# A change to a kernel

A Trainium2 kernel in raw Bass. Each change is traced through the code before it is run; then its result is given, and at the end why.

## The inputs

From the reference program:

~~~python
D_MODEL = 1024
BATCH = 1
SEQ = 512
DEPTH = 1
GDN_HEADS = 8
GDN_DK = 128
GDN_DV = 128
GDN_CONV = 4
CHUNK = 64
SC_WIDTH = D_MODEL
SC_CONV = 3
D_FF_RAW = (8 * D_MODEL + 2) // 3
D_FF = (D_FF_RAW + 255) // 256 * 256
EPS = 1e-6
N_MOD = 6
QK_W = GDN_HEADS * GDN_DK
V_W = GDN_HEADS * GDN_DV
QKV_W = 2 * QK_W + V_W
Q_OFF = 0
K_OFF = Q_OFF + QK_W
V_OFF = K_OFF + QK_W
Z_OFF = V_OFF + V_W
A_OFF = Z_OFF + V_W
BETA_OFF = A_OFF + GDN_HEADS
SCB_OFF = BETA_OFF + GDN_HEADS
SCC_OFF = SCB_OFF + SC_WIDTH
SCX_OFF = SCC_OFF + SC_WIDTH
GA_OFF = SCX_OFF + SC_WIDTH
GB_OFF = GA_OFF + D_MODEL
IN_COLS = GB_OFF + D_MODEL
DEPTH_2 = 2
N_MIXERS = 4
NORM_EPS = 1e-6
ROPE_THETA = 10000.0
HEAD_DIM = 64
NEG_INF = -1e30
POOL_WINDOWS = (2, 4, 8, 16)
POOL_GROUP = D_MODEL // len(POOL_WINDOWS)
DIFF_HEADS = D_MODEL // (2 * HEAD_DIM)
DIFF_SUBLN_EPS = 1e-5
Q_BLOCK = 128
LRU_WIDTH = D_MODEL
LRU_BLOCKS = D_MODEL // HEAD_DIM
LRU_BLOCK_DIM = LRU_WIDTH // LRU_BLOCKS
LRU_CONV = 4
def setup_inputs(seed=0):
    out = dict(first_inputs(seed))
    for name, value in second_inputs(seed + 1).items():
        if name != "x":
            out[name + "_2"] = value
    return out
def setup_inputs(seed=0):
    import zlib
    import numpy as np
    out = dict(_drawn_inputs(seed))
    spreads = {}
    factors = {'norm1_w': 6.455,
     'gdn_norm_w': 64.0,
     'norm2_w': 64.0,
     'diff_lam_q1_2': 4.619,
     'diff_lam_k1_2': 3.298,
     'diff_lam_k2_2': 2.911,
     'ffn_conv_b_2': 4.737,
     'gdn_a_log': 3.138}
    for name, (base, spread) in spreads.items():
        noise = np.random.default_rng([zlib.crc32(name.encode()), seed]).standard_normal(out[name].shape)
        drawn = base * np.exp(spread * noise) if base else spread * noise
        out[name] = jnp.asarray(drawn.astype(out[name].dtype))
    for name, factor in factors.items():
        out[name] = (out[name] * factor).astype(out[name].dtype)
    return out
~~~

## The kernel

This version passes the check below. Parts that the changes do not touch are left out, as marked.

~~~python
from contextlib import ExitStack
import numpy as np
import concourse.bass as bass
from concourse import mybir
F32, F32R, I32 = mybir.dt.float32, mybir.dt.float32r, mybir.dt.int32
ALU = mybir.AluOpType
ACT = mybir.ActivationFunctionType
AX_X = mybir.AxisListType.X
MULT, ADD, SUB = ALU.mult, ALU.add, ALU.subtract
P = 128
T = 512
D = 1024
KD = D // P
NC = T // P
H = 8
FF = 2816
KF = FF // P
UPS = KF // 2
RING = 4
WINDOWS = (2, 4, 8, 16)
EDGE = WINDOWS[-1] // 2
LEVELS = 6
EPS = 1e-6
SUBLN_EPS = 1e-5
LAM_INIT = 0.8 - 0.6 * float(np.exp(-0.3))
Q0, K0, V0, Z0 = 0, D, 2 * D, 3 * D
AB0 = 4 * D
SCB0 = AB0 + 2 * H
SCC0, SCX0 = SCB0 + D, SCB0 + 2 * D
GA0, GB0 = SCB0 + 3 * D, SCB0 + 4 * D
SH1, SC1, G1, SH2, SC2, G2, SHF, SCF = range(0, 64, 8)
V_BADA, V_BADAF, V_N1, V_N2, V_NF, V_C, V_MIX, V_PSC, V_FIN = 0, 48, 64, 72, 80, 88, 96, 112, 120
V_CONV, V_SCONV, V_GNW, V_SUB = 128, 224, 248, 249
V_FCW = (256, 384)
# ... lines 35 to 41 stand in the diff
S_HALF, S_GNW, S_PI2, S_SUB, S_LAM = 0, 1, 2, 3, 4
S_DT = 5
S_MS, S_RSTD, S_KSQ, S_KSS, S_KN = 8, 12, 16, 20, 24
S_EG, S_ELAST, S_ELEFT, S_LEFT, S_OMS, S_ON = 28, 32, 36, 40, 44, 48
S_KB, S_KBEG, S_KDEC, S_G = 52, 56, 60, 64
S_MAX, S_NEG, S_SUM, S_REC, S_L = 16, 20, 24, 28, 32
def constants():
    s, c = np.arange(P)[:, None], np.arange(P)[None, :]
    tile = np.zeros((P, C_COL + 8), np.float32)
# ... lines 51 to 53 left out
    tile[:, C_LOW:C_LOW + P] = np.where(c >= s, 0.0, FORBIDDEN)
    tile[:, C_L1:C_L1 + P] = (s % 2 == 0) & (c == s + 1)
    inv = (np.float32(10000.0) ** (-np.arange(0, 64, 2, dtype=np.float32) / np.float32(64))).astype(np.float32)
# ... lines 57 to 62 stand in the diff
        masks[:, n, :] = (s // (2 * b) == c // (2 * b)) & (s % (2 * b) < b) & (c % (2 * b) >= b)
    t = np.arange(T)
    edges = [w / (np.minimum(t + w // 2, T) - np.maximum(t - w // 2, 0)) for w in WINDOWS]
# ... lines 66 to 68 left out
    def __init__(self, n0, step=0, i=0):
        self.n0, self.step, self.i = n0, step, i
        self.slot, self.raw = n0 % RING, n0 % 2
        self.before = n0 + step * i
        self.loads = n0 // 2 + (step // 2) * i
    def ahead(self):
        return Tile(self.n0 + RING, self.step, self.i)
class Stage:
    def __init__(self, tile0, tiles, base, banks, times):
        self.tile0, self.tiles, self.base, self.banks, self.times = tile0, tiles, base, banks, times
    def tile(self, t, i):
        return Tile(self.tile0 + t, self.tiles, i) if self.times > 1 else Tile(self.tile0 + t)
    def out(self, j, i):
        b = self.banks[j]
        loop = self.banks.count(b) * i if self.times > 1 else 0
        return b, self.base[b] + self.banks[:j].count(b) + loop
    def after_first(self):
        base = [n + self.banks.count(b) for b, n in enumerate(self.base)]
# ... lines 87 to 90 left out
    def stage(self, tiles, banks, times=1):
# ... lines 92 to 97 left out
DVE_STEPS = ["g_col", "kss", "decay_arg", "g_left", "kb", "kb_decay", "lower", "u_pairs", "u0", "q_g", "qk"]
# ... lines 99 to 134 left out
def step(steps, name, h):
    return len(steps) * h + (2 + steps.index(name))
def heads(steps, h):
    return len(steps) * h + 1
def block_kernel(nc, a, out):
    stream = Stream()
    AB = stream.stage(1, [0])
    QKVZ = stream.stage(4, [1, 0, 1, 0])
    HEAD = stream.stage(8, [0, 1] * 4, H - 1)
    LAST = stream.stage(4, [0, 1] * 2)
    GATE_B = stream.stage(4, [0, 1] * 2, 2)
    GATE = stream.stage(8, [0, 1] * 4, 2)
    WO = stream.stage(4, [0, 1, 5, 6], 2)
    UP = [stream.stage(4, [0, 1, 5, 6], UPS)]
    DOWN = [stream.stage(12, [0, 1] * 2, 2)]
    POOLW = stream.stage(2, [0, 1] * 4)
    UP.append(stream.stage(4, [0, 1, 5, 6], UPS))
    DOWN.append(stream.stage(12, [0, 1] * 2, 2))
    ATT_Q = stream.stage(3, [0, 1, 0])
# ... lines 154 to 156 left out
    ATT_WO = stream.stage(1, [0, 1] * 4)
# ... lines 158 to 160 left out
    N_MIX, N_FFN, N_OUT1, N_POOL, N_FFN0, N_ATT, N_FFN1, N_OUT2 = range(8)
    SPLIT_NORMS = (N_MIX, N_FFN, N_FFN0, N_ATT, N_FFN1)
    POOL_SUMS = (N_MIX, N_FFN, N_OUT1, N_ATT, N_OUT2)
    DVE_SUMS = (N_POOL, N_FFN0, N_FFN1)
    SCALED_NORMS = (N_MIX, N_FFN, N_OUT1, N_FFN0, N_ATT, N_FFN1, N_OUT2)
    def split_base(r):
        return KD * SPLIT_NORMS.index(r)
    def scaled_base(r):
        return KD * SCALED_NORMS.index(r)
# ... lines 170 to 174 left out
    with ctx:
# ... lines 176 to 187 left out
        h_hi = sb("h_hi", [P, KD, T], F32R)
        h_lo = sb("h_lo", [P, KD, T], F32R)
        cst = sb("cst", [P, C_COL + 8])
        masks = sb("masks", [P, LEVELS, P])
        vec = sb("vec", [P, 4 * P])
        mod = sb("mod", [P, 64])
        wsc = sb("wsc", [P, 3, KD])
# ... lines 195 to 203 left out
        sq_sum = sb("sq_sum", [P, T])
        sq_tmp = sb("sq_tmp", [P, T])
        tmp = sb("tmp", [P, 6, T])
        wide = place[0]
# ... lines 208 to 213 stand in the diff
        ada0_sum = sb("ada0_sum", [P, 2 * D], at=wide + 18432 + 65536)
        ab_f = sb("ab_f", [P, T], at=wide)
        ab = [sb(f"ab{n}", [P, NC, 2 * H], at=wide + 2048 + 256 * n) for n in range(7)]
# ... lines 217 to 225 left out
        ada_w = sb("ada_w", [P, 2, KD // 2, P], at=work + 2048 * len(names))
# ... lines 227 to 255 left out
        def bank(b):
            return ps[:, b, :]
        def chunks(v):
            return v.rearrange("p (n c) -> p n c", n=NC)
        def part(v, n):
            return v[:, P * n:P * n + P]
# ... lines 262 to 265 left out
        def col4(c):
            return small[:, c:c + NC]
        def dyn(buf, m):
            if isinstance(m, int):
                return buf[:, m]
            return buf[:, bass.ds(m, 1), :].rearrange("p o t -> p (o t)")
        def col(buf, c):
            return buf[:, c:c + 1] if isinstance(c, int) else buf[:, bass.ds(c, 1)]
        def head_cols(tok, c):
            if isinstance(c, int):
                return tok[:, :, c]
            return tok[:, :, bass.ds(c, 1)].rearrange("p n o -> p (n o)")
        def sem(name):
            return ctx.enter_context(nc.semaphore(name))
        w_landed = [sem("w_landed0"), sem("w_landed1")]
        hi_ready, lo_ready = sem("hi_ready"), sem("lo_ready")
        tile_done = sem("tile_done")
        out_used = {b: sem(f"out_used{b}") for b in (0, 1, 5, 6)}
        cst_in, pack_in, x_in, ab_in = sem("cst_in"), sem("pack_in"), sem("x_in"), sem("ab_in")
        ada_in = [sem(f"ada_in{n}") for n in range(4)]
        edges_in, pos_in, lam_in_s, out_done = sem("edges_in"), sem("pos_in"), sem("lam_in_s"), sem("out_done")
        pro_pe, pro_act, pro_dve, pro_pool = sem("pro_pe"), sem("pro_act"), sem("pro_dve"), sem("pro_pool")
        x_even, x_odd = sem("x_even"), sem("x_odd")
        ada0_own, ab_act, ab_dve, ab_pe = sem("ada0_own"), sem("ab_act"), sem("ab_dve"), sem("ab_pe")
# ... lines 290 to 296 stand in the diff
        ada_land = [sem("ada_land0"), sem("ada_land1")]
        ada_own = sem("ada_own")
        sc_split, mixed, mix_hi, mix_lo = sem("sc_split"), sem("mixed"), sem("mix_hi"), sem("mix_lo")
        f_act, f_dve, f_hi, f_lo = sem("f_act"), sem("f_dve"), sem("f_hi"), sem("f_lo")
        pl_dve, pl_pool, pl_hi, pl_lo = sem("pl_dve"), sem("pl_pool"), sem("pl_hi"), sem("pl_lo")
        t_pe, t_dve, t_act, t_pool = sem("t_pe"), sem("t_dve"), sem("t_act"), sem("t_pool")
        rp_pe, rp_act, rp_dve, wo_add = sem("rp_pe"), sem("rp_act"), sem("rp_dve"), sem("wo_add")
        fin_pe, fin_act = sem("fin_pe"), sem("fin_act")
        wo_out, pl_out = sem("wo_out"), sem("pl_out")
        def rows(w):
            return w.rearrange("(k p) c -> p k c", p=P)
        w_in, w_ada, w_ada_f = rows(a["w_in"][0]), rows(a["w_ada"][0]), rows(a["w_ada_f"])
# ... lines 309 to 317 left out
        def double(engine, bufs, n):
            src, dst = bufs[0] if n == 0 else bufs[1 + (n - 1) % 2], bufs[1 + n % 2]
            back, ahead, cut = (1, 0, 1) if n == 0 else (1 << (n - 1), 1 << (n - 1), 1 << n)
            lo, hi = cut, T + 2 * EDGE - cut
# ... lines 322 to 324 left out
        def _(sp):
# ... lines 326 to 367 left out
            for t in range(2):
                tile = POOLW.tile(t, 0)
                sp.wait_ge(lo_ready, tile.before - 1)
                dst = raw[:, tile.raw].rearrange("p (g k e) c -> p (g k) (e c)", g=2, k=2)
# ... lines 372 to 380 left out
            def wo_rows(stage, i, h):
                tile = stage.tile(0, i)
                sp.wait_ge(lo_ready, tile.before - 1)
                sp.dma_start(raw[:, tile.raw], w_ao[bass.ds(h * P, P), :].rearrange("p (m c) -> p m c", c=P))\
                  .then_inc(w_landed[tile.raw], 16)
            for t, which in enumerate((1, 0, 2)):
                load(ATT_0.tile(t, 0), cols(w_qkv, P + which * D))
            with sp.Fori(0, H - 2) as i:
                wo_rows(ATT_H, i, i)
                for t, which in enumerate((1, 0, 2)):
                    load(ATT_H.tile(1 + t, i), cols(w_qkv, i * P + (which * D + 2 * P)))
# ... lines 392 to 397 left out
            sp.wait_ge(out_done, 16 * KD)
        @block.gpsimd
# ... lines 400 to 455 stand in the diff
                    add(w, w, cact[:, 1, 4 * half:4 * half + 4].unsqueeze(2).to_broadcast([P, 4, P]), MULT)
                    add(w[:, 0:2], w[:, 0:2], w[:, 2:4])
                    add(w[:, 0] if half else ada_s[:, j], w[:, 0], w[:, 1])
# ... lines 459 to 465 stand in the diff
                    if n >= 2:
                        pool.wait_ge(g_pe, step(PE_STEPS, f"y{n - 2}", h))
# ... lines 468 to 475 stand in the diff
                nc.gpsimd.tensor_tensor(col4(S_ON), col4(S_OMS), minus_half, ALU.pow).then_inc(g_pool, 1)
# ... lines 477 to 499 stand in the diff
                nc.gpsimd.tensor_tensor(col4(S_ON), col4(S_OMS), minus_half, ALU.pow).then_inc(t_pool, 1)
            def add_projection(stage, i, h):
# ... lines 502 to 507 left out
            with pool.Fori(0, H - 2) as i:
                add_projection(ATT_H, i, i)
                att_head(i + 1)
# ... lines 511 to 517 stand in the diff
            def split(tile):
                if isinstance(tile.before, int) and tile.before >= N_TILES:
                    return
                act.wait_ge(w_landed[tile.raw], 16 * tile.loads + 16)
                if tile.n0 >= RING:
                    act.wait_ge(tile_done, tile.before - 3)
                nc.scalar.activation(w_hi[:, tile.slot], raw[:, tile.raw], ACT.Copy).then_inc(hi_ready, 1)
            def next_tile(stage, t, i):
                tile = stage.tile(t, i)
                split(tile.ahead())
                act.wait_ge(tile_done, tile.before + 1)
                return stage.out(t, i)
            def normed(r, scale, shift):
# ... lines 531 to 557 stand in the diff
            act.dma_start(cst[:], a["const_tile"]).then_inc(cst_in, 16)
            act.dma_start(masks[:], a["const_masks"]).then_inc(cst_in, 16)
# ... lines 560 to 563 left out
            for first, src in ((V_BADA, by_tile(a["b_ada"][0])), (V_BADAF, by_tile(a["b_ada_f"])),
# ... lines 565 to 572 left out
                act.dma_start(pack[first % P:first % P + src.shape[0], first // P, :], src).then_inc(pack_in, 16)
# ... lines 574 to 576 left out
            for m in range(1, KD, 2):
                act.wait_ge(pro_pe, m + 1)
                nc.scalar.activation(x[:, m], bank(m), ACT.Copy).then_inc(x_odd, 1)
            act.wait_ge(pro_dve, 3)
            nc.scalar.activation(cact[:, 0], vec[:, V_C:V_C + KD], ACT.Tanh, scale=0.5).then_inc(pro_act, 1)
# ... lines 582 to 588 stand in the diff
            act.wait_ge(ab_dve, 1)
            nc.scalar.activation(ab[1][:], ab[0][:], ACT.Abs).then_inc(ab_act, 1)
            act.wait_ge(ab_act, 1)
            nc.scalar.activation(ab[1][:], ab[1][:], ACT.Exp, scale=-1.0).then_inc(ab_act, 1)
            act.wait_ge(ab_in, 32)
            nc.scalar.activation(alog[:], alog[:], ACT.Exp).then_inc(ab_act, 1)
            def conv_tap(stage, t, i, n, hh):
                b, before = stage.out(t, i)
                act.wait_ge(tile_done, stage.tile(t, i).before + 1)
                nc.scalar.activation(conv_bufs[n][:], bank(b), ACT.Copy, scale=col(vec, hh + (V_CONV + 72 + 8 * n)))\
                  .then_inc(cv_act, 1)
            def conv_tanh(stage, t, i, n, hh):
                b, before = stage.out(t, i)
                act.wait_ge(out_used[b], before + 1)
                if not (isinstance(hh, int) and hh == 0 and n == 0):
                    act.wait_ge(cv_dve, 10 * hh + 3 * n)
                nc.scalar.activation(gd["th"][:], conv_bufs[n][:], ACT.Tanh, scale=0.5).then_inc(cv_act, 1)
            def z_tile(stage, t, i, hh):
                b, before = stage.out(t, i)
                act.wait_ge(tile_done, stage.tile(t, i).before + 1)
                nc.scalar.activation(gd["z_g"][:], bank(b), ACT.Copy, scale=small[:, S_GNW:S_GNW + 1]).then_inc(cv_act, 1)
                act.wait_ge(cv_dve, 10 * hh + 9)
                nc.scalar.activation(gd["th"][:], bank(b), ACT.Tanh, scale=0.5).then_inc(out_used[b], 1)
# ... lines 612 to 614 left out
            for n in range(3):
                split(QKVZ.tile(n, 0).ahead())
                conv_tap(QKVZ, n, 0, n, 0)
                conv_tanh(QKVZ, n, 0, n, 0)
            split(QKVZ.tile(3, 0).ahead())
            z_tile(QKVZ, 3, 0, 0)
            def head(stage, i, h):
                more = stage is HEAD
                def ahead(t):
                    split(stage.tile(t, i).ahead())
# ... lines 625 to 673 left out
                nc.scalar.activation(gd["dec"][:], bank(3), ACT.Square).then_inc(g_act, 1)
                if more:
# ... lines 676 to 678 left out
                    nc.scalar.activation(dyn(ga_t, h), bank(b), ACT.Tanh, scale=0.5).then_inc(out_used[b], 1)
                after_dve("o_scale")
                nc.scalar.activation(dyn(og_hi, h), gd["low_d"][:], ACT.Copy).then_inc(g_act, 1)
# ... lines 682 to 686 left out
                else:
                    b, before = next_tile(stage, 3, i)
                    nc.scalar.activation(dyn(ga_t, h), bank(b), ACT.Tanh, scale=0.5).then_inc(out_used[b], 1)
            with act.Fori(0, H - 1) as h:
                head(HEAD, h, h)
            head(LAST, 0, H - 1)
            act.wait_ge(out_used[LAST.out(2, 0)[0]], LAST.out(2, 0)[1] + 1)
            act.wait_ge(g_dve, heads(DVE_STEPS, H))
            nc.scalar.activation(sc_hi[:], sc_out[:], ACT.Copy).then_inc(sc_split, 1)
            act.wait_ge(sc_split, 2)
            with act.Fori(0, 2) as i:
                for t in range(4):
                    b, before = next_tile(GATE_B, t, i)
                    nc.scalar.activation(dyn(gb_t, 4 * i + t), bank(b), ACT.Tanh, scale=0.5).then_inc(out_used[b], 1)
            with act.Fori(0, 2) as i:
                for m in range(4):
                    split(GATE.tile(2 * m, i).ahead())
# ... lines 704 to 712 stand in the diff
                nc.scalar.activation(tmp[:, 1], tmp[:, 0], ACT.Abs).then_inc(rp_act, 1)
                act.wait_ge(rp_act, 2)
                nc.scalar.activation(at["cos"][:], tmp[:, 1], ACT.Sin, bias=small[:, S_PI2:S_PI2 + 1], scale=-1.0)\
                  .then_inc(rp_act, 1)
            def feed_forward(f):
                base = 0 if f == 0 else 2 * UPS + 4 * UPS * (f - 1)
                with act.Fori(0, UPS) as i:
                    for j in range(2):
                        b, before = next_tile(UP[f], 2 * j, i)
                        if f == 0:
                            nc.scalar.activation(tmp[:, j], bank(b), ACT.Tanh, scale=0.5).then_inc(f_act, 1)
                        else:
                            nc.scalar.activation(tmp[:, 2 + j], bank(b), ACT.Identity,
                                                 bias=col(vec, 2 * i + (V_FCB + KF * (f - 1) + j)),
                                                 scale=col(vec, 2 * i + (V_FCW[f - 1] + KF + j))).then_inc(f_act, 1)
                            act.wait_ge(out_used[b], before + 1)
                            nc.scalar.activation(tmp[:, j], tmp[:, 2 + j], ACT.Gelu).then_inc(f_act, 1)
                        split(UP[f].tile(2 * j + 1, i).ahead())
                        b, before = UP[f].out(2 * j + 1, i)
                        act.wait_ge(out_used[b], before + 1)
# ... lines 733 to 747 stand in the diff
                act.wait_ge(pl_dve, POOL_STEP[m // 2])
                nc.scalar.activation(p_hi[:, m], pool_d[:, m], ACT.Copy, scale=col(vec, V_MIX + m)).then_inc(pl_hi, 1)
            for m in range(KD):
                b, before = POOLW.out(m, 0)
                act.wait_ge(out_used[b], before + 1)
                square(N_FFN0, m)
            for t in range(2):
                split(POOLW.tile(t, 0).ahead())
            normed_hi(N_FFN0)
# ... lines 757 to 760 left out
            def rope_tile(stage, t, j, i, n, name):
                tile = stage.tile(t, i)
                split(tile.ahead())
# ... lines 764 to 771 left out
                nc.scalar.activation(at[name][:], at["rot"][:], ACT.Copy).then_inc(rp_act, 1)
# ... lines 773 to 788 left out
            def att_head(stage, i, h, wo, nxt):
                t0, j0 = (1, KD) if wo else (0, 0)
                for q in range(NC):
# ... lines 792 to 796 left out
                    for c in range(2):
                        s = 2 * (q % 2) + c
                        e = nc.scalar.activation(prob[:, q % 2, c], bank(2 + s), ACT.Exp, bias=small[:, S_NEG + s:S_NEG + s + 1],
                                                 scale=0.125, accum_out=small[:, S_SUM + s:S_SUM + s + 1])
# ... lines 801 to 828 left out
            for m in range(KD):
                b, before = ATT_WO.out(m, 0)
                act.wait_ge(out_used[b], before + 1)
                square(N_FFN1, m)
            split(ATT_WO.tile(0, 0).ahead())
            normed_hi(N_FFN1)
# ... lines 835 to 838 left out
        def _(dve):
            def split(tile):
                if isinstance(tile.before, int) and tile.before >= N_TILES:
                    return
                dve.wait_ge(hi_ready, tile.before + 1)
                nc.vector.tensor_tensor(w_lo[:, tile.slot], raw[:, tile.raw], w_hi[:, tile.slot].bitcast(F32), SUB)\
                  .then_inc(lo_ready, 1)
            def next_tile(stage, t, i):
                tile = stage.tile(t, i)
                split(tile.ahead())
# ... lines 849 to 884 stand in the diff
                    dve.wait_ge(n_hi, split_base(r) + m + 1)
                    nc.vector.tensor_tensor(h_lo[:, m], tmp[:, 2 + m % 4], h_hi[:, m].bitcast(F32), SUB).then_inc(h_ready, 1)
                for m in range(KD):
                    if m >= 4:
                        if r == N_OUT2:
                            dve.wait_ge(fin_pe, m - 3)
                        else:
                            dve.wait_ge(h_ready, split_base(r) + m - 3)
                    nc.vector.scalar_tensor_tensor(tmp[:, 2 + m % 4], x[:, m], vec[:, gain + m:gain + m + 1], bank(3), MULT, MULT)\
                      .then_inc(n_ht, 1)
                    if r in SPLIT_NORMS and m:
                        lo(m - 1)
                if r in SPLIT_NORMS:
                    lo(KD - 1)
            nc.vector.memset(raw[:], 0.0).then_inc(pro_dve, 1)
            nc.vector.memset(small[:], 0.0).then_inc(pro_dve, 1)
            for m in range(0, KD, 2):
                dve.wait_ge(pro_pe, m + 1)
                nc.vector.tensor_copy(x[:, m], bank(m)).then_inc(x_even, 1)
# ... lines 904 to 917 left out
            for turn, n in enumerate((0, 2, 3)):
                dve.wait_ge(ada_in[n], 16)
                total = ada0_sum[:, T * n:T * n + T]
                for k in range(KD):
                    src = ada0[:, k, T * n:T * n + T]
                    if k == 0:
                        nc.vector.tensor_scalar(total, src, cact[:, 1, k:k + 1], None, MULT).then_inc(ada0_own, 1)
                    else:
                        dve.wait_ge(ada0_own, KD * turn + k)
                        nc.vector.scalar_tensor_tensor(total, src, cact[:, 1, k:k + 1], total, MULT, ADD).then_inc(ada0_own, 1)
                if turn == 1:
                    mean_squares(N_MIX)
            split(Tile(0))
            split(Tile(1))
            dve.wait_ge(pro_pe, 10)
            nc.vector.tensor_tensor(mod[:, 0:16], bank(1)[:, 0:16], vec[:, V_BADA:V_BADA + 16], ADD).then_inc(pro_dve, 1)
# ... lines 934 to 940 stand in the diff
            b, before = next_tile(AB, 0, 0)
            nc.vector.tensor_scalar(ab_f[0:2 * H], bank(b)[0:2 * H], small[0:2 * H, S_DT:S_DT + 1], None, ADD)\
# ... lines 943 to 997 left out
            for n in range(3):
                split(QKVZ.tile(n, 0).ahead())
                conv_taps(QKVZ, n, 0, n, 0)
                conv_silu(n, 0)
            split(QKVZ.tile(3, 0).ahead())
            z_silu(QKVZ, 3, 0, 0)
            def head(stage, i, h):
                more = stage is HEAD
                scx, scb = (4, 5) if more else (1, 2)
                def ahead(t):
                    split(stage.tile(t, i).ahead())
# ... lines 1009 to 1032 left out
                def own(name):
# ... lines 1034 to 1062 left out
                for n in range(NC):
                    qk = nc.vector.scalar_tensor_tensor(part(gd["qk_t"], n), part(bank(6), n), small[:, S_KN + n:S_KN + n + 1],
# ... lines 1065 to 1162 left out
            with dve.Fori(0, 2) as i:
                for t in range(4):
                    split(GATE_B.tile(t, i).ahead())
# ... lines 1166 to 1181 left out
            with dve.Fori(0, 2) as i:
                for t in range(4):
                    b, before = WO.out(t, i)
                    tile = WO.tile(t, i)
                    xm = dyn(x, 4 * i + t)
# ... lines 1187 to 1205 left out
            def feed_forward(f):
                base = 0 if f == 0 else 2 * UPS + 4 * UPS * (f - 1)
                own = 2 * UPS * (f - 1)
                with dve.Fori(0, UPS) as i:
                    for j in range(2):
# ... lines 1211 to 1227 left out
                        else:
                            dve.wait_ge(f_act, 4 * i + (base + 2 * j + 2))
                            nc.vector.tensor_tensor(gu, tmp[:, j], bank(bu), MULT).then_inc(out_used[bu], 1)
# ... lines 1231 to 1233 left out
                def down(i):
                    for m in range(4):
                        for c in range(2):
                            split(DOWN[f].tile(3 * m + c, i).ahead())
                        last = DOWN[f].tile(3 * m + 2, i)
                        dve.wait_ge(tile_done, last.before + 1)
                        b, before = DOWN[f].out(m, i)
                        xm = dyn(x, 4 * i + m)
                        if f == 0:
                            nc.vector.scalar_tensor_tensor(xm, bank(b), col(mod, 4 * i + (G2 + m)), xm, MULT, ADD)\
                              .then_inc(out_used[b], 1)
                        else:
                            nc.vector.tensor_tensor(xm, xm, bank(b), ADD).then_inc(out_used[b], 1)
                        split(last.ahead())
# ... lines 1248 to 1250 left out
                    down(0)
                    down(1)
# ... lines 1253 to 1259 stand in the diff
            nc.vector.tensor_copy(pos_f[32:33], pos_i[0:1]).then_inc(rp_dve, 1)
            nc.vector.memset(win[0][:], 0.0).then_inc(pl_dve, 1)
            token_factor(N_POOL)
# ... lines 1263 to 1265 left out
            inside = slice(EDGE, EDGE + T)
# ... lines 1267 to 1270 left out
            def less_centre(bufs, group, count):
# ... lines 1272 to 1276 left out
                nc.vector.scalar_tensor_tensor(pool_d[:, 2 * group:2 * group + 2], total[:, :, inside], 1.0 / width,
                                               bufs[0][:, :, inside], MULT, SUB).then_inc(pl_dve, 1)
                assert count + 2 == POOL_STEP[group]
            def pool_lo(group):
                for m in (2 * group, 2 * group + 1):
                    dve.wait_ge(pl_hi, m + 1)
                    nc.vector.scalar_tensor_tensor(p_lo[:, m], pool_d[:, m], vec[:, V_MIX + m:V_MIX + m + 1],
                                                   p_hi[:, m].bitcast(F32), MULT, SUB).then_inc(pl_lo, 1)
# ... lines 1285 to 1296 left out
            dve.wait_ge(n_ht, scaled_base(N_OUT1) + KD)
# ... lines 1298 to 1318 left out
            mixed_in(1)
            pool_lo(last_group)
# ... lines 1321 to 1327 stand in the diff
            feed_forward(1)
            normed_gain(N_ATT, V_MIX + KD)
# ... lines 1330 to 1335 left out
            nc.vector.scalar_tensor_tensor(small[0:1, S_SUM:S_SUM + 1], small[0:1, S_NEG:S_NEG + 1], LAM_INIT,
                                           small[0:1, S_NEG + 1:S_NEG + 2], ADD, SUB).then_inc(rp_dve, 1)
            def rope_tile(stage, t, j, i, n, name):
                split(stage.tile(t, i).ahead())
# ... lines 1340 to 1351 left out
            split(ATT_Q.tile(2, 0).ahead())
            dve.wait_ge(rp_pe, 2)
            nc.vector.tensor_copy(small[:, S_LAM:S_LAM + 1], bank(7)[:, 0:1]).then_inc(t_dve, 1)
            def att_head(stage, i, h, wo, nxt):
                t0, j0 = (1, KD) if wo else (0, 0)
                def own(name):
# ... lines 1358 to 1394 left out
                if wo:
                    split(stage.tile(0, i).ahead())
# ... lines 1397 to 1399 left out
                nc.vector.tensor_scalar(col4(S_OMS), bank(7)[:, 0:NC], SUBLN_EPS, None, ADD).then_inc(t_dve, 1)
# ... lines 1401 to 1405 left out
                nc.vector.tensor_tensor(at["ao_lo"][:], at["o_n"][:], at["ao_hi"][:].bitcast(F32), SUB).then_inc(t_dve, 1)
                if nxt:
                    split(stage.tile(t0 + 2, i).ahead())
            att_head(ATT_0, 0, 0, False, True)
            with dve.Fori(0, H - 2) as i:
# ... lines 1411 to 1413 left out
            for m in range(KD):
# ... lines 1415 to 1418 left out
                    dve.wait_ge(tile_done, ATT_WO.tile(0, 0).before + 1)
                nc.vector.tensor_tensor(x[:, m], x[:, m], bank(b), ADD).then_inc(out_used[b], 1)
# ... lines 1421 to 1427 stand in the diff
            normed_gain(N_OUT2, V_FIN)
        @block.tensor
        def _(pe):
            def open_out(out):
                b, before = out
                if not (isinstance(before, int) and before == 0):
                    pe.wait_ge(out_used[b], before)
                return b
            def term(dst, tile, k, hi, lo, first, last):
                nc.tensor.matmul(dst, w_hi[:, tile.slot, k], hi, start=first, stop=False)
                nc.tensor.matmul(dst, w_hi[:, tile.slot, k], lo, start=False, stop=False)
                return nc.tensor.matmul(dst, w_lo[:, tile.slot, k], hi, start=False, stop=last)
            def quarter(stage, t, j, i, q):
# ... lines 1441 to 1444 left out
                for k in (2 * q, 2 * q + 1):
                    last = term(bank(stage.banks[j]), tile, k, h_hi[:, k], h_lo[:, k], k == 0, k == KD - 1)
                if q == 3:
                    last.then_inc(tile_done, 1)
            def eighth(stage, t, i, k):
# ... lines 1450 to 1453 left out
                last = term(bank(stage.banks[t]), tile, k, h_hi[:, k], h_lo[:, k], k == 0, k == KD - 1)
                if k == KD - 1:
                    last.then_inc(tile_done, 1)
            def product(stage, t, i, hi, lo):
# ... lines 1458 to 1460 left out
                for k in range(KD):
                    last = term(bank(b), tile, k, hi[:, k], lo[:, k], k == 0, k == KD - 1)
                last.then_inc(tile_done, 1)
            def turn(dst, src, n_rows=P):
                return nc.tensor.transpose(dst, src, ident[0:n_rows, 0:n_rows])
            def product_group(outs, hi, lo, ready, together=KD):
# ... lines 1467 to 1471 left out
                for k in range(together):
                    pe.wait_ge(ready[0], ready[1] + k + 1)
                    for tile, b in pairs:
                        last = term(bank(b), tile, k, hi[:, k], lo[:, k], k == 0, k == KD - 1)
                        if k == KD - 1:
                            last.then_inc(tile_done, 1)
                for n, (tile, b) in enumerate(pairs):
                    for k in range(together, KD):
                        if n == 0:
                            pe.wait_ge(ready[0], ready[1] + k + 1)
                        last = term(bank(b), tile, k, hi[:, k], lo[:, k], False, k == KD - 1)
                    if together < KD:
                        last.then_inc(tile_done, 1)
            def rows_of(b, c):
                for n in range(NC):
                    t = turn(part(bank(b), n), small[:, c + n:c + n + 1].to_broadcast([P, P]))
# ... lines 1488 to 1498 stand in the diff
                    sums(r)
                pe.wait_ge(n_pool, r + 1)
                rows_of(3, S_RSTD).then_inc(n_pe, 1)
            pe.wait_ge(x_in, 16)
            pe.wait_ge(cst_in, 32)
            for m in range(KD):
                for n in range(NC):
                    t = turn(part(bank(m), n), x_tok[:, n, P * m:P * m + P])
                t.then_inc(pro_pe, 1)
            pe.wait_ge(pack_in, 16 * 17)
            pe.wait_ge(x_even, 1)
# ... lines 1510 to 1512 left out
            pe.wait_ge(x_odd, 1)
# ... lines 1514 to 1540 left out
            def head(stage, i, h, fills):
# ... lines 1542 to 1637 left out
            def feed_forward(f, r):
# ... lines 1639 to 1644 left out
                with pe.Fori(0, 2) as i:
                    for m in range(4):
                        b = open_out(DOWN[f].out(m, i))
                        for c in range(3):
# ... lines 1649 to 1651 left out
                            for k in range(min(KD, KF - KD * c)):
                                n = KD * c + k
                                last = term(bank(b), tile, k, act_hi[:, n], act_lo[:, n], n == 0, n == KF - 1)
# ... lines 1655 to 1661 left out
            for t in range(2):
                tile = POOLW.tile(t, 0)
                pe.wait_ge(lo_ready, tile.before + 1)
                for j in range(4):
                    group, half = divmod(4 * t + j, 2)
                    b = open_out(POOLW.out(4 * t + j, 0))
                    pe.wait_ge(pl_lo, 2 * group + 2)
                    for k in range(2):
                        n = 2 * group + k
                        last = term(bank(b), tile, 4 * (group % 2) + 2 * k + half, p_hi[:, n], p_lo[:, n], k == 0, k == 1)
# ... lines 1672 to 1680 left out
            def projection(stage, i, h, ms):
# ... lines 1682 to 1685 left out
                for m in ms:
                    b = open_out(stage.out(m, i))
                    last = term(bank(b), tile, m, at["ao_hi"][:], at["ao_lo"][:], True, True)
# ... lines 1689 to 1762 left out
    arrays.update(const_tile=tile, const_masks=masks, const_edges=edges)
# ... lines 1764 to 1769 left out
~~~

## The check

Each version is built for the chip and then run in the instruction-level simulator with its race detector on. The run must end, and the outputs must be finite and agree with the reference within bounds. A version can fail by a data race, a semaphore race, a deadlock, NaN or inf, wrong values, a read of memory that it has not written, or a refusal by the build. The simulator fills memory that was never written with NaN and refuses most reads of bytes that still belong to an earlier tile.

## Change 1, to the kernel above

~~~diff
--- before.py
+++ after.py
@@ -35,7 +35,7 @@
 V_FCB, V_FFN = 322, 366
 PACK_ROWS = (128, 122, 126, 66)
 C_ID, C_ONE, C_LOW, C_L1, C_UP, C_COL = 0, P, 2 * P, 3 * P, 4 * P, 5 * P
-C_FREQ, C_SIGN, C_MEAN, C_ZERO = C_COL, C_COL + 1, C_COL + 2, C_COL + 4
+C_FREQ, C_SIGN, C_MEAN, C_INVD, C_ZERO = C_COL, C_COL + 1, C_COL + 2, C_COL + 3, C_COL + 4
 TWO_PI = (6.28125, 0.0019350051879882812, 3.0199157663e-07)
 FORBIDDEN = -1e4
 MAGIC = 12582912.0
@@ -57,6 +57,7 @@
     tile[:, C_FREQ] = np.tile(inv, 4)
     tile[:, C_SIGN] = np.where(np.arange(P) % 64 < 32, -1.0, 1.0)
     tile[:, C_MEAN] = 1.0 / P
+    tile[:, C_INVD] = 1.0 / D
     masks = np.zeros((P, LEVELS, P), np.float32)
     for n in range(LEVELS):
         b = 2 << n
@@ -208,6 +209,7 @@
         end = nc.sbuf_usable_end // 64 * 64
         ident, ones = cst[:, C_ID:C_ID + P], cst[:, C_ONE:C_ONE + P]
         one_col = cst[:, C_ONE:C_ONE + 1]
+        inv_d_col = cst[:, C_INVD:C_INVD + 1]
         x_tok = sb("x_tok", [P, NC, D], at=wide)
         pack = sb("pack", [P, 4, P], at=wide + 16384)
         ada0 = sb("ada0", [P, KD, 2 * D], at=wide + 18432)
@@ -290,7 +292,7 @@
         mod_ready = sem("mod_ready")
         sq_own, sq_done = sem("sq_own"), sem("sq_done")
         fsq_act, fsq_add = sem("fsq_act"), sem("fsq_add")
-        n_pe, n_dve, n_pool = sem("n_pe"), sem("n_dve"), sem("n_pool")
+        n_pe, n_dve, n_pool, sq_last = sem("n_pe"), sem("n_dve"), sem("n_pool"), sem("sq_last")
         n_t, n_ht, n_hi, h_ready = sem("n_t"), sem("n_ht"), sem("n_hi"), sem("h_ready")
         g_pe, g_dve, g_act, g_pool = sem("g_pe"), sem("g_dve"), sem("g_act"), sem("g_pool")
         cv_act, cv_dve, sc_dve = sem("cv_act"), sem("cv_dve"), sem("sc_dve")
@@ -400,56 +402,42 @@
         def _(pool):
             minus_half = small[:, S_HALF:S_HALF + 1].to_broadcast([P, NC])
             done = {"own": 0, "sum": 0}
-            def clear_sum():
-                nc.gpsimd.memset(sq_sum[:], 0.0).then_inc(sq_own, 1)
-                done["own"] += 1
-                pool.wait_ge(sq_own, done["own"])
-            def add_square(xm, own, summed):
-                if not (isinstance(summed, int) and summed == 0):
-                    pool.wait_ge(sq_done, summed)
-                nc.gpsimd.tensor_tensor(sq_tmp[:], xm, xm, MULT).then_inc(sq_own, 1)
-                pool.wait_ge(sq_own, own + 1)
-                nc.gpsimd.tensor_tensor(sq_sum[:], sq_sum[:], sq_tmp[:], ADD).then_inc(sq_done, 1)
-            def sum_in_loop(stage):
-                clear_sum()
-                with pool.Fori(0, 2) as i:
-                    for m in range(4):
-                        b, before = stage.out(m, i)
-                        pool.wait_ge(out_used[b], before + 1)
-                        add_square(dyn(x, 4 * i + m), 4 * i + (done["own"] + m), 4 * i + (done["sum"] + m))
-                done["own"] += KD
-                done["sum"] += KD
-            def sum_flat(ready):
-                clear_sum()
-                for m in range(KD):
-                    ready(m)
-                    add_square(x[:, m], done["own"], done["sum"])
+            def add_square(m):
+                if m == 0:
+                    nc.gpsimd.tensor_tensor(sq_sum[:], x[:, m], x[:, m], MULT).then_inc(sq_done, 1)
+                else:
+                    pool.wait_ge(sq_done, done["sum"])
+                    nc.gpsimd.tensor_tensor(sq_tmp[:], x[:, m], x[:, m], MULT).then_inc(sq_own, 1)
                     done["own"] += 1
-                    done["sum"] += 1
+                    pool.wait_ge(sq_own, done["own"])
+                    nc.gpsimd.tensor_tensor(sq_sum[:], sq_sum[:], sq_tmp[:], ADD).then_inc(sq_done, 1)
+                done["sum"] += 1
             def factor(r):
                 pool.wait_ge(n_dve, r + 1)
                 nc.gpsimd.tensor_tensor(col4(S_RSTD), col4(S_MS), minus_half, ALU.pow).then_inc(n_pool, 1)
+            def sum_seven(stage):
+                for m in range(KD - 1):
+                    b, before = stage.out(m % 4, m // 4)
+                    pool.wait_ge(out_used[b], before + 1)
+                    add_square(m)
             pool.wait_ge(pro_dve, 2)
             nc.gpsimd.memset(small[:, S_HALF:S_HALF + 1], -0.5).then_inc(pro_pool, 1)
             pool.wait_ge(pro_pool, 1)
-            sum_flat(lambda m: pool.wait_ge(x_odd if m % 2 else x_even, m // 2 + 1))
+            for m in range(KD):
+                pool.wait_ge(x_odd if m % 2 else x_even, m // 2 + 1)
+                add_square(m)
             factor(N_MIX)
-            def head(h):
+            def ada_load(h, j, half):
+                ks = slice(4 * half, 4 * half + 4)
+                src = w_ada[:, ks, bass.ds(h * (4 * P) + (2 * D + j * P), P)] if j < 4 else \
+                    w_ada_f[:, ks, bass.ds(h * (2 * P) + (j - 4) * P, P)]
+                nc.gpsimd.dma_start(ada_w[:, half], src).then_inc(ada_land[half], 16)
+            def head(h, more):
                 own = [42 * h + 1]
-                def ada_load(j, half):
-                    ks = slice(4 * half, 4 * half + 4)
-                    src = w_ada[:, ks, bass.ds(h * (4 * P) + (2 * D + j * P), P)] if j < 4 else \
-                        w_ada_f[:, ks, bass.ds(h * (2 * P) + (j - 4) * P, P)]
-                    nc.gpsimd.dma_start(ada_w[:, half], src).then_inc(ada_land[half], 16)
                 def add(dst, a, b, op=ADD):
                     nc.gpsimd.tensor_tensor(dst, a, b, op).then_inc(ada_own, 1)
                     own[0] += 1
                     pool.wait_ge(ada_own, own[0])
-                pool.wait_ge(ada_own, own[0])
-                ada_load(0, 0)
-                ada_load(0, 1)
-                pool.wait_ge(g_dve, step(DVE_STEPS, "kss", h))
-                nc.gpsimd.tensor_tensor(col4(S_KN), col4(S_KSS), minus_half, ALU.pow).then_inc(g_pool, 1)
                 def modulation(j, half):
                     w = ada_w[:, half]
                     pool.wait_ge(ada_land[half], 96 * h + 16 * (j + 1))
@@ -459,7 +447,13 @@
                     if half:
                         add(ada_s[:, j], ada_s[:, j], w[:, 0])
                     if j < 5:
-                        ada_load(j + 1, half)
+                        ada_load(h, j + 1, half)
+                    elif more:
+                        ada_load(h + 1, 0, half)
+                modulation(0, 0)
+                pool.wait_ge(g_dve, step(DVE_STEPS, "kss", h))
+                nc.gpsimd.tensor_tensor(col4(S_KN), col4(S_KSS), minus_half, ALU.pow).then_inc(g_pool, 1)
+                modulation(0, 1)
                 pool.wait_ge(g_pe, heads(PE_STEPS, h))
                 pool.wait_ge(g_dve, step(DVE_STEPS, "lower", h))
                 for n in range(LEVELS):
@@ -468,8 +462,8 @@
                     nc.gpsimd.tensor_tensor(chunks(low_part[n % 2][:]), chunks(gd["low"][:]), every(masks[:, n]), MULT)\
                       .then_inc(g_pool, 1)
                     if n >= 1:
-                        modulation((n - 1) // 2, (n - 1) % 2)
-                for n in range(LEVELS - 1, 12):
+                        modulation((n + 1) // 2, (n + 1) % 2)
+                for n in range(LEVELS + 1, 12):
                     modulation(n // 2, n % 2)
                 pool.sem_inc(g_pool, 1)
                 pool.wait_ge(g_dve, step(DVE_STEPS, "o_mean", h))
@@ -477,23 +471,25 @@
             pool.wait_ge(ab_dve, AB_LINKS)
             pool.sem_inc(g_pool, 1)
             pool.sem_inc(ada_own, 1)
+            for half in range(2):
+                ada_load(0, 0, half)
             with pool.Fori(0, H - 1) as h:
-                head(h)
-            head(H - 1)
+                head(h, True)
+            head(H - 1, False)
             pool.wait_ge(mixed, KD)
             pool.wait_ge(mix_lo, KD)
-            sum_in_loop(WO)
+            sum_seven(WO)
             factor(N_FFN)
-            sum_in_loop(DOWN[0])
+            sum_seven(DOWN[0])
             factor(N_OUT1)
+            factor(N_POOL)
             nc.gpsimd.memset(win_l[0][:], 0.0).then_inc(pl_pool, 1)
-            factor(N_POOL)
             pool.wait_ge(pl_dve, POOL_NORMED)
             for n in range(len(WINDOWS)):
                 pool.wait_ge(pl_pool, n + 1)
                 double(nc.gpsimd, win_l, n).then_inc(pl_pool, 1)
             factor(N_FFN0)
-            sum_in_loop(DOWN[1])
+            sum_seven(DOWN[1])
             factor(N_ATT)
             def att_head(h):
                 pool.wait_ge(t_dve, step(ATT_DVE, "mean", h))
@@ -511,7 +507,7 @@
             add_projection(ATT_7, 0, H - 2)
             att_head(H - 1)
             factor(N_FFN1)
-            sum_in_loop(DOWN[2])
+            sum_seven(DOWN[2])
             factor(N_OUT2)
         @block.scalar
         def _(act):
@@ -531,27 +527,28 @@
                 base = scaled_base(r)
                 for m in range(KD):
                     act.wait_ge(n_t, base + m + 1)
-                    dst = x[:, m] if r == N_OUT1 else tmp[:, 2 + m % 2]
-                    if m >= 2 and r in SPLIT_NORMS:
-                        act.wait_ge(h_ready, split_base(r) + m - 1)
-                    nc.scalar.activation(dst, tmp[:, m % 2], ACT.Identity, bias=shift(m), scale=scale(m)).then_inc(n_ht, 1)
-                    if r in SPLIT_NORMS:
-                        act.wait_ge(n_ht, base + m + 1)
-                        nc.scalar.activation(h_hi[:, m], dst, ACT.Copy).then_inc(n_hi, 1)
-                    if r == N_OUT1 and m:
+                    nc.scalar.activation(x[:, m], tmp[:, m % 2], ACT.Identity, bias=shift(m), scale=scale(m)).then_inc(n_ht, 1)
+                    if m:
                         act.wait_ge(n_ht, base + m)
                         square(N_POOL, m - 1)
-                if r == N_OUT1:
-                    act.wait_ge(n_ht, base + KD)
-                    square(N_POOL, KD - 1)
+                act.wait_ge(n_ht, base + KD)
+                square(N_POOL, KD - 1)
+            def shifted_hi(r, shift):
+                for m in range(KD):
+                    act.wait_ge(n_ht, scaled_base(r) + m + 1)
+                    nc.scalar.activation(h_hi[:, m], tmp[:, 2 + m % 4], ACT.Identity, bias=shift(m)).then_inc(n_hi, 1)
             def normed_hi(r):
                 for m in range(KD):
                     act.wait_ge(n_ht, scaled_base(r) + m + 1)
                     nc.scalar.activation(h_hi[:, m], tmp[:, 2 + m % 4], ACT.Copy).then_inc(n_hi, 1)
             def square(r, m):
                 if m >= 4:
-                    act.wait_ge(fsq_add, (KD - 1) * DVE_SUMS.index(r) + max(1, m - 4))
+                    act.wait_ge(fsq_add, (KD - 2) * DVE_SUMS.index(r) + max(1, m - 4))
                 nc.scalar.activation(tmp[:, 2 + m % 4], x[:, m], ACT.Square).then_inc(fsq_act, 1)
+            def square_last(stage):
+                b, before = stage.out(3, 1)
+                act.wait_ge(out_used[b], before + 1)
+                nc.scalar.activation(tmp[:, 5], x[:, KD - 1], ACT.Square).then_inc(sq_last, 1)
             def output(m):
                 act.wait_ge(fin_pe, m + 1)
                 nc.scalar.activation(o_tok[:, :, P * m:P * m + P], chunks(bank(4 + m % 2)), ACT.Copy).then_inc(fin_act, 1)
@@ -582,7 +579,7 @@
             split(Tile(0))
             split(Tile(1))
             act.wait_ge(mod_ready, 1)
-            normed(N_MIX, lambda m: col(wsc[:, 0], m), lambda m: col(mod, SH1 + m))
+            shifted_hi(N_MIX, lambda m: col(mod, SH1 + m))
             split(Tile(2))
             split(Tile(3))
             split(AB.tile(0, 0).ahead())
@@ -704,9 +701,10 @@
                     split(GATE.tile(2 * m + 1, i).ahead())
                     act.wait_ge(mixed, 4 * i + (m + 1))
                     nc.scalar.activation(dyn(h_hi, 4 * i + m), dyn(ga_t, 4 * i + m), ACT.Copy).then_inc(mix_hi, 1)
-            with act.Fori(0, 2) as i:
-                for t in range(4):
-                    split(WO.tile(t, i).ahead())
+            for n in range(KD):
+                if n == KD - 1:
+                    square_last(WO)
+                split(WO.tile(n % 4, n // 4).ahead())
             def rope_tables():
                 act.wait_ge(rp_dve, 8)
                 nc.scalar.activation(at["sin"][:], tmp[:, 0], ACT.Sin).then_inc(rp_act, 1)
@@ -733,15 +731,12 @@
                         nc.scalar.activation(dyn(act_hi, 2 * i + j), tmp[:, 4 + j], ACT.Copy).then_inc(f_hi, 1)
                 if f == 1:
                     rope_tables()
-                if f == 2:
-                    for n in range(24):
-                        split(DOWN[f].tile(n % 12, n // 12).ahead())
-                else:
-                    with act.Fori(0, 2) as i:
-                        for t in range(12):
-                            split(DOWN[f].tile(t, i).ahead())
+                for n in range(24):
+                    if n == 23:
+                        square_last(DOWN[f])
+                    split(DOWN[f].tile(n % 12, n // 12).ahead())
             act.wait_ge(mod_ready, 2)
-            normed(N_FFN, lambda m: col(wsc[:, 1], m), lambda m: col(mod, SH2 + m))
+            shifted_hi(N_FFN, lambda m: col(mod, SH2 + m))
             feed_forward(0)
             normed(N_OUT1, lambda m: col(wsc[:, 2], m), lambda m: col(mod, SHF + m))
             for m in range(KD):
@@ -849,36 +844,40 @@
                 dve.wait_ge(tile_done, tile.before + 1)
                 return stage.out(t, i)
             def add_square(r, m):
-                base = (KD - 1) * DVE_SUMS.index(r)
+                base = (KD - 2) * DVE_SUMS.index(r)
                 dve.wait_ge(fsq_act, KD * DVE_SUMS.index(r) + m + 1)
                 if m > 1:
                     dve.wait_ge(fsq_add, base + m - 1)
                 nc.vector.tensor_tensor(sq_sum[:], tmp[:, 2] if m == 1 else sq_sum[:], tmp[:, 2 + m % 4], ADD).then_inc(fsq_add, 1)
             def mean_squares(r):
                 dve.wait_ge(n_pe, 2 * r + 1)
-                nc.vector.tensor_scalar(col4(S_MS), bank(2)[:, 0:NC], 1.0 / D, EPS, MULT, ADD).then_inc(n_dve, 1)
+                nc.vector.tensor_scalar(col4(S_MS), bank(2)[:, 0:NC], EPS, None, ADD).then_inc(n_dve, 1)
             def token_factor(r):
                 if r != N_MIX:
                     mean_squares(r)
                 dve.wait_ge(n_pe, 2 * r + 2)
-            def lo_part(r, m):
-                dve.wait_ge(n_hi, split_base(r) + m + 1)
-                nc.vector.tensor_tensor(h_lo[:, m], tmp[:, 2 + m % 2], h_hi[:, m].bitcast(F32), SUB).then_inc(h_ready, 1)
             def normed(r):
                 token_factor(r)
                 for m in range(KD):
                     if m >= 2:
                         dve.wait_ge(n_ht, scaled_base(r) + m - 1)
                     nc.vector.tensor_tensor(tmp[:, m % 2], x[:, m], bank(3), MULT).then_inc(n_t, 1)
-                    if r in SPLIT_NORMS and m:
-                        lo_part(r, m - 1)
-                    if r == N_OUT1 and m >= 3:
+                    if m >= 3:
                         add_square(N_POOL, m - 2)
-                if r == N_OUT1:
-                    add_square(N_POOL, KD - 2)
-                    add_square(N_POOL, KD - 1)
-                if r in SPLIT_NORMS:
-                    lo_part(r, KD - 1)
+                add_square(N_POOL, KD - 2)
+            def normed_shift(r, scale, shift):
+                token_factor(r)
+                def lo(m):
+                    dve.wait_ge(n_hi, split_base(r) + m + 1)
+                    nc.vector.scalar_tensor_tensor(h_lo[:, m], tmp[:, 2 + m % 4], shift(m), h_hi[:, m].bitcast(F32), ADD, SUB)\
+                      .then_inc(h_ready, 1)
+                for m in range(KD):
+                    if m >= 4:
+                        dve.wait_ge(h_ready, split_base(r) + m - 3)
+                    nc.vector.scalar_tensor_tensor(tmp[:, 2 + m % 4], x[:, m], scale(m), bank(3), MULT, MULT).then_inc(n_ht, 1)
+                    if m:
+                        lo(m - 1)
+                lo(KD - 1)
             def normed_gain(r, gain):
                 token_factor(r)
                 def lo(m):
@@ -934,7 +933,7 @@
             dve.wait_ge(pro_dve, 6)
             nc.vector.scalar_tensor_tensor(wsc[:, 0], mod[:, SC1:SC1 + KD], 1.0, vec[:, V_N1:V_N1 + KD], ADD, MULT)\
               .then_inc(mod_ready, 1)
-            normed(N_MIX)
+            normed_shift(N_MIX, lambda m: col(wsc[:, 0], m), lambda m: col(mod, SH1 + m))
             split(Tile(2))
             split(Tile(3))
             dve.wait_ge(ab_in, 32)
@@ -1253,7 +1252,7 @@
                 else:
                     with dve.Fori(0, 2) as i:
                         down(i)
-            normed(N_FFN)
+            normed_shift(N_FFN, lambda m: col(wsc[:, 1], m), lambda m: col(mod, SH2 + m))
             feed_forward(0)
             normed(N_OUT1)
             dve.wait_ge(pos_in, 16)
@@ -1321,7 +1320,6 @@
             mixed_in(2)
             mixed_in(3)
             add_square(N_FFN0, KD - 2)
-            add_square(N_FFN0, KD - 1)
             for t in range(2):
                 split(POOLW.tile(t, 0).ahead())
             normed_gain(N_FFN0, V_FFN)
@@ -1421,7 +1419,6 @@
                 if m >= 3:
                     add_square(N_FFN1, m - 2)
             add_square(N_FFN1, KD - 2)
-            add_square(N_FFN1, KD - 1)
             split(ATT_WO.tile(0, 0).ahead())
             normed_gain(N_FFN1, V_FFN + KD)
             feed_forward(2)
@@ -1488,11 +1485,19 @@
                 return t
             def sums(r):
                 if r in POOL_SUMS:
-                    pe.wait_ge(sq_done, KD * (POOL_SUMS.index(r) + 1))
+                    pe.wait_ge(sq_done, KD + (KD - 1) * POOL_SUMS.index(r))
                 else:
-                    pe.wait_ge(fsq_add, (KD - 1) * (DVE_SUMS.index(r) + 1))
+                    pe.wait_ge(fsq_add, (KD - 2) * (DVE_SUMS.index(r) + 1))
+                last = r == N_MIX
                 for n in range(NC):
-                    s = nc.tensor.matmul(bank(2)[:, n:n + 1], part(sq_sum, n), one_col, start=True, stop=True)
+                    s = nc.tensor.matmul(bank(2)[:, n:n + 1], part(sq_sum, n), inv_d_col, start=n == 0, stop=last, skip_group_check=True)
+                if not last:
+                    if r in POOL_SUMS:
+                        pe.wait_ge(sq_last, POOL_SUMS.index(r))
+                    else:
+                        pe.wait_ge(fsq_act, KD * (DVE_SUMS.index(r) + 1))
+                    for n in range(NC):
+                        s = nc.tensor.matmul(bank(2)[:, n:n + 1], part(tmp[:, 5], n), inv_d_col, start=False, stop=True, skip_group_check=True)
                 s.then_inc(n_pe, 1)
             def norm(r):
                 if r != N_MIX:
~~~

### Trace

1. Hunks in order.
- Constants: new `C_INVD = C_COL + 3`, filled with `1.0 / D`; view `inv_d_col` of `cst`.
- Semaphores: new `sq_last`.
- Pool: `add_square(m)` drops the memset, with m = 0 writing `sq_sum` directly. `sum_seven` covers x[:, 0..6]. `ada_load` is hoisted and prefetches the next head, and `modulation(0, *)` moves earlier. `factor(N_POOL)` precedes the `win_l` memset.
- ACT: `normed` keeps only the N_OUT1 form. `shifted_hi` is new, as is `square_last` into `tmp[:, 5]`. The `fsq_add` base becomes KD-2, and the WO and DOWN split loops are unrolled.
- DVE: `add_square` base is KD-2 and `mean_squares` only adds EPS. `normed` serves N_OUT1 only. `normed_shift` is used for N_MIX and N_FFN, and the last `add_square` calls are removed.
- PE: `sums` uses `inv_d_col` and a second pass over `tmp[:, 5]` in bank 2.

2. Constant column. The tile is `C_COL + 8` wide. Offsets 0 to 3 hold FREQ, SIGN, MEAN and INVD, and C_ZERO is at 4. PE already waits `cst_in` 32. No clash.

3. Does the split accumulation in bank 2 lose columns? Matmul n = 0 has `start=True`, clearing the written bits of the whole bank on all four quadrants. Columns 1, 2 and 3 then find clear bits and overwrite. The second pass has `start=False` everywhere and adds. The Trainium skill's PSUM page gives this as a valid idiom for disjoint columns. For N_MIX only the first pass runs, over all eight squares. The values hold.

4. Pool sums. N_MIX: m = 0 raises `sq_done` to 1, and m = 1..7 raise it to 8. Each later sum adds 7. PE waits 8 + 7*index, giving 8, 15, 22, 29, 36, which agrees. Could m = 0 overwrite `sq_sum` while PE still reads the previous sum? The preceding `factor` waits `n_dve`, which follows `n_pe`, which follows that read. For m >= 1, `sq_tmp` is rewritten only after `sq_done` reaches the prior add. Closed.

5. DVE sums. Adds m = 1..6 make six per norm, which is KD-2. ACT `square(r, 7)` reuses slot 5, holding m = 3, after `fsq_add` base + 3, which is the add of m = 3. PE waits `fsq_act` 8*(index+1) before reading `tmp[:, 5]`. Consistent.

6. `square_last`. The calls are WO, DOWN[0], DOWN[1], DOWN[2], giving `sq_last` 1 to 4. The PE waits are POOL_SUMS indices 1 to 4. In DOWN, ACT pauses before the split for n = 23. DVE's last `down` needs hi parts for the ahead tiles of 21 and 22, issued before the pause, then updates x and only afterwards does `split(last.ahead())`. No cycle there. For WO the order of update and split lies in omitted lines; nothing printed shows a cycle.

7. Modulation prefetch. Per head there are six half-0 calls of 3 adds and six half-1 calls of 4, totalling 42, which matches `42 * h + 1`. Indices run 0, 1, then (n+1) = 2..6, then 7..11: twelve calls. Loads per half are six per head, matching `96 * h + 16 * (j + 1)`, with the prefetch supplying j = 0. `modulation(0, 0)` now writes `ada_s[:, 0]` before the `heads(PE_STEPS, h)` wait. Whether PE could still be reading head h-1's value depends on omitted PE lines. Pool's `sem_inc(g_pool, 1)`, followed by its wait on DVE `o_mean`, stands between the two writes, so no race is shown.

8. `normed_shift` at N_MIX. For m = 0 it writes `tmp[:, 2]` and n_ht becomes 1. ACT `shifted_hi` waits `n_ht` 1, writes `h_hi[:, 0]` and increments `n_hi`. `lo(0)` runs after m = 1. For m = 4 the wait is `h_ready` 1, already issued as `lo(0)`. For m = 7 it waits 4. The subtraction (tmp + shift) - h_hi gives the right residue. After N_MIX n_ht = 8, and after N_FFN it is 16.

9. Does `n_t` keep pace as well? The only printed increment is in DVE `normed`: `nc.vector.tensor_tensor(tmp[:, m % 2], x[:, m], bank(3), MULT).then_inc(n_t, 1)`. Before the change `normed` ran for N_MIX, N_FFN and N_OUT1, so n_t stood at 16 when N_OUT1 began. Now N_MIX and N_FFN go through `normed_shift`, which increments `n_ht` and `h_ready` but never `n_t`. So n_t is 0 at the start of N_OUT1.

10. ACT's consumer is unchanged: `base = scaled_base(r)` and `act.wait_ge(n_t, base + m + 1)`. SCALED_NORMS still begins `(N_MIX, N_FFN, N_OUT1, ...)`, so base is 8 * 2 = 16. ACT at m = 0 waits for n_t >= 17.

11. Following the other side: DVE `normed(N_OUT1)` issues m = 0 and m = 1, taking n_t to 2. At m = 2 it waits `n_ht` >= `scaled_base(N_OUT1) + 1` = 17. n_ht is 16, and the 17th increment belongs to the ACT instruction behind its wait for n_t 17. Even with all eight increments n_t could reach only 8. Could an omitted line supply sixteen more? In the passing version the three `normed` calls gave exactly 0, 8 and 16 as bases, so the old counts leave no extra source.

12. Weighing. ACT waits for n_t 17 while n_t stays at 2, and DVE waits for n_ht 17 while it stays at 16. stands as printed; PE and Pool then starve. This happens on every schedule, whereas the `ada_s` and WO questions rest on unseen lines and are only possible. The forecast is a deadlock at the N_OUT1 norm.

Verdict before the run: it deadlocks (chance of passing: 3 in 100).

### Result

The version failed with a data race.

~~~text
RaceCondition: Single-core race (core 0)
READ(wsc_59) without proper synchronization with prior op WRITE(wsc_59) which is DVE instruction #44, but this READ is only synchronized with DVE instructions through #43.
Prior Instruction I-3355 : DVE TensorScalarPtr wait:S[pro_dve]>=6 out=[dt.float32@wsc_59_set:[[24, 128], [1, 8]]] in=[dt.float32@mod_58_set+8:[[64, 128], [1, 8]], 1, dt.float32@vec_57_set+64:[[512, 128], [1, 8]]] op0=AluOpType.add reverse0=False op1=AluOpType.mult reverse1=False apply_transpose=False is_tensor_scalar_addr=False is_scalar_tensor_tensor=True is_tensor_tensor_scan=False negate_second_output=False  update:S[mod_ready]++1
Current Instruction I-3357 : DVE TensorScalarPtr wait:S[n_pe]>=2 out=[dt.float32@tmp_70_set+1024:[[3072, 128], [1, 512]]] in=[dt.float32@x_52_set:[[4096, 128], [1, 512]], dt.float32@wsc_59_set:[[24, 128], [1, 1]], dt.float32@ps_set+1536:[[4096, 128], [1, 512]]] op0=AluOpType.mult reverse0=False op1=AluOpType.mult reverse1=False apply_transpose=False is_tensor_scalar_addr=False is_scalar_tensor_tensor=True is_tensor_tensor_scan=False negate_second_output=False  update:S[n_ht]++1
~~~

## Trying a fix

I-3355 is the DVE write of `wsc[:, 0]`, DVE instruction #44, raising `mod_ready`. I-3357 is the first multiply of `normed_shift(N_MIX, ...)`; its `n_pe` wait synchronizes it with DVE only through #43. The change moved the scale read from ACT, which waits for `mod_ready` 1, to DVE, which does not. Program order alone does not make the write visible, so DVE needs that wait before the call. N_FFN's scale and shift moved likewise, behind ACT's `mod_ready` 2; their writes are left out, but DVE likely needs the same wait. Steps 9 to 12 name another real fault behind this race: `n_t` now counts N_OUT1 alone, so ACT must wait for `m + 1`, without the base of 16.

~~~diff
--- before.py
+++ after.py
@@ -527,5 +527,5 @@
                 base = scaled_base(r)
                 for m in range(KD):
-                    act.wait_ge(n_t, base + m + 1)
+                    act.wait_ge(n_t, m + 1)
                     nc.scalar.activation(x[:, m], tmp[:, m % 2], ACT.Identity, bias=shift(m), scale=scale(m)).then_inc(n_ht, 1)
                     if m:
@@ -934,4 +934,5 @@
             nc.vector.scalar_tensor_tensor(wsc[:, 0], mod[:, SC1:SC1 + KD], 1.0, vec[:, V_N1:V_N1 + KD], ADD, MULT)\
               .then_inc(mod_ready, 1)
+            dve.wait_ge(mod_ready, 1)
             normed_shift(N_MIX, lambda m: col(wsc[:, 0], m), lambda m: col(mod, SH1 + m))
             split(Tile(2))
@@ -1253,4 +1254,5 @@
                     with dve.Fori(0, 2) as i:
                         down(i)
+            dve.wait_ge(mod_ready, 2)
             normed_shift(N_FFN, lambda m: col(wsc[:, 1], m), lambda m: col(mod, SH2 + m))
             feed_forward(0)
~~~

Both DVE scale reads now follow the counts that ACT trusted, and those counts must be reached before ACT can feed the norms, so the waits should add no cycle. N_OUT1 runs with `n_t` from 1 to 8, while `n_ht` still starts at 16. The remaining risk is a hidden fault in left-out lines: the early `ada_s` write against PE, or DVE's split order in WO. A pass is likelier than not. Chance of passing: 77 in 100.

The patched version passed the check.

The pass confirms that the race is cured and that no second fault stops the run; the patched version was not run on a chip. The `mod_ready` 1 wait adds only the missing order. The `mod_ready` 2 wait was a guess at left-out lines, and earlier waits may already give that order. The corrected `n_t` count rests on printed lines. The try ties the order through #43 to the `n_pe` wait, which the message does not say: in the printed lines the chain behind `n_pe` 2 goes back only to `mean_squares(N_MIX)`, and the `pro_dve` 6 wait of I-3355, just after the write of `mod[:, 0:16]`, fits #43 better. Nothing of the change is given up.

## Why change 1 failed

When the Vector engine reads bytes that it wrote itself, a pointer scalar included, the read needs a wait on the write's increment or on one ordered after it, or an explicit drain in between. The Trainium skill's VectorE page says that the DRAIN does not make a same-engine read-after-write safe, and reports a `[P,1]` statistic read stale as the next op's scalar, so a chip is exposed too. This writer and timing were not run on a chip. Before the change, `act.wait_ge(mod_ready, 1)` protected the read.

The trace in hindsight. Step 8 misses the fault. It rightly checks the `n_ht`, `n_hi` and `h_ready` counts and the residue, but does not ask who wrote `scale(m)`. The printed context shows that writer directly above the call; after it, before the first multiply, `token_factor` waits only for `n_pe`.

Steps 9 to 11 hold: the deadlock at N_OUT1 follows from the printed counts. The failing run did not reach it, since N_MIX comes first, and the patched version changes that count together with the wait, so no run showed the deadlock alone. Step 12 ranked wrongly: it weighed only the `ada_s` and WO questions against the deadlock, while the missing order at N_MIX is just as independent of the schedule and is met earlier.

To carry over. When a read moves to another engine, even to the one that wrote the bytes, check that this engine waits on the write's increment or on one ordered after it, or, if it wrote the bytes itself, that an explicit drain stands in between, because the old consumer's wait does not move with the read.
